# A change to a kernel

A Trainium2 kernel in Tile. Each change is traced through the code before it is run; then its result is given, and at the end why.

## The inputs

From the reference program:

~~~python
D_MODEL = 1024
BATCH = 1
SEQ = 256
DEPTH = 1
N_META = 16
ATTN_HEADS = 4
ATTN_HEAD_DIM = 64
ATTN_VALUE_DIM = 2 * ATTN_HEAD_DIM
ATTN_WIDTH = ATTN_HEADS * ATTN_VALUE_DIM
CONV_WIDTH = D_MODEL - ATTN_WIDTH
CONV_K = 3
MIX_WIDTH = ATTN_WIDTH + CONV_WIDTH
IN_PROJ_WIDTH = 3 * ATTN_WIDTH + 3 * CONV_WIDTH
N_EXPERTS = 16
EC_CAPACITY_FACTOR = 2
D_FF_EXPERT = 2 * D_MODEL
ROPE_THETA = 10000.0
Q_BLOCK = 128
NORM_EPS = 1e-6
N_BRANCHES = 4
BRANCH_WIDTH = 512
D_FF = 4 * D_MODEL
DN_HEADS = 4
DN_HEAD_DIM = 128
DN_CONV = 4
DN_CHUNK = 64
MLA_HEADS = 4
MLA_Q_RANK = 256
MLA_KV_RANK = 128
MLA_NOPE = 128
MLA_ROPE = 64
MLA_V = 128
MLA_QK_DIM = MLA_NOPE + MLA_ROPE
SG_GROUPS = 4
SG_GROUP_DIM = 128
SG_CHUNK = 128
FOX_HEADS = 4
FOX_HEAD_DIM = 128
D_IN = sum(IN_SPLITS)
_drawn_inputs = setup_inputs
def setup_inputs(seed=0):
    out = dict(first_inputs(seed))
    for name, value in second_inputs(seed + 1).items():
        if name != "x":
            out[name + "_2"] = value
    return out
def setup_inputs(seed=0):
    import zlib
    import numpy as np
    out = dict(_drawn_inputs(seed))
    spreads = {}
    factors = {'lambda_q1': 8.0,
     'attn_subln_g': 3.729,
     'ffn_norm_g': 3.964,
     'mla_q_norm_g_2': 6.351,
     'mla_kv_norm_g_2': 3.432,
     'mla_qk_q_g_2': 6.075,
     'mla_qk_k_g_2': 6.016,
     'fox_q_norm_g_2': 4.181,
     'fox_k_norm_g_2': 4.613,
     'dn_out_norm_g_2': 3.466,
     'sg_v_norm_g_2': 4.938,
     'sg_b_s_2': 3.411}
    for name, (base, spread) in spreads.items():
        noise = np.random.default_rng([zlib.crc32(name.encode()), seed]).standard_normal(out[name].shape)
        drawn = base * np.exp(spread * noise) if base else spread * noise
        out[name] = __import__('jax').numpy.asarray(drawn.astype(out[name].dtype))
    for name, factor in factors.items():
        out[name] = (out[name] * factor).astype(out[name].dtype)
    return out
~~~

## The kernel

This version passes the check below. Parts that the changes do not touch are left out, as marked.

~~~python
from contextlib import ExitStack
import numpy as np
import concourse.bass as bass
import concourse.tile as tile
from concourse import mybir
F32 = mybir.dt.float32
F32R = mybir.dt.float32r
BF = mybir.dt.bfloat16
I32 = mybir.dt.int32
AF = mybir.ActivationFunctionType
ALU = mybir.AluOpType
AX = mybir.AxisListType
# ... lines 13 to 54 left out
    g.raws = [ctx.enter_context(tc.tile_pool(name="raw", bufs=g.RAWB))]
    g.slots, g.nchunk = g.raws[:1], -1
    g.wh = ctx.enter_context(tc.tile_pool(name="wh", bufs=g.HB))
# ... lines 58 to 80 left out
def chunk(g, src, a, b, cols=False):
# ... lines 82 to 84 left out
    r = pool.tile([128, 2048], F32, tag="raw", name="raw")
# ... lines 86 to 95 left out
    for x in xs:
        aa, bb = x.shape[1], x.shape[2]
        h = g.wh.tile([128, 1024], F32R, tag="wh", name="wh")[:, : aa * bb].rearrange("p (a b) -> p a b", a=aa)
        l = g.wl.tile([128, 1024], F32R, tag="wl", name="wl")[:, : aa * bb].rearrange("p (a b) -> p a b", a=aa)
# ... lines 100 to 111 left out
def block1(g):
    tc, nc, I = g.tc, g.nc, g.I
    with ExitStack() as c1:
# ... lines 115 to 133 left out
        pA = cA.enter_context(tc.tile_pool(name="pA", bufs=1))
        ps = cA.enter_context(tc.tile_pool(name="psA", bufs=2, space=PSUM))
        pt = cA.enter_context(tc.tile_pool(name="psT", bufs=2, space=PSUM))
# ... lines 137 to 160 left out
            p = pt.tile([128, 512], F32, tag="pt", name="ptx")
# ... lines 162 to 168 left out
        pA = cA.enter_context(tc.tile_pool(name="pA2", bufs=1))
        wA = cA.enter_context(tc.tile_pool(name="wA", bufs=2))
        w3 = cA.enter_context(tc.tile_pool(name="w3", bufs=3))
        qT = pA.tile([128, 4, L1], F32, name="qT")
        kT = pA.tile([128, 4, L1], F32, name="kT")
# ... lines 174 to 181 left out
            r = pt.tile([128, 512], F32, tag="pt", name="rope_r")
# ... lines 183 to 187 left out
        def attend(h):
            for i, (rows, col) in enumerate(TT):
                s = pz.tile([128, 2, 512], F32, tag="pz", name="scores")
                for j in range(2):
                    nc.tensor.matmul(
                        s[:rows, j, :L1],
                        qT[64 * j : 64 * j + 64, h, col : col + rows],
                        kT[64 * j : 64 * j + 64, h, :],
# ... lines 196 to 215 left out
                p = pt.tile([128, 512], F32, tag="pt", name="aT_p")
# ... lines 217 to 238 left out
            p = pt.tile([128, 512], F32, tag="pt", name="mixT_p")
# ... lines 240 to 250 left out
            q = pt.tile([128, 512], F32, tag="pt", name="v_p")
# ... lines 252 to 269 left out
        for kd, hf in order:
            base = kinds[kd] + hf * 256
            wh, wl = chunk(g, I["w_in"][0][:, base : base + 256].rearrange("(k p) f -> p k f", p=128), 8, 256, cols=True)
            for j in range(2):
# ... lines 274 to 280 left out
                if kd == "q":
                    rope(qT[:, b], p, 0.125)
                elif kd == "k":
                    rope(kT[:, b], p, 1.0)
# ... lines 285 to 307 left out
        pt = c1.enter_context(tc.tile_pool(name="psR", bufs=4, space=PSUM))
# ... lines 309 to 331 left out
            p = pt.tile([128, 512], F32, tag="pt", name="xT_p")
# ... lines 333 to 351 left out
            p = pt.tile([128, 512], F32, tag="pt", name="h_p")
            pm = pt.tile([128, 512], F32, tag="pt", name="hm_p")
# ... lines 354 to 364 left out
        if g.dbg and "h1" in g.dbg:
            nc.sync.dma_start(g.dbg["h1"][0:16], xin[2][0:16])
            for i in range(2):
                nc.sync.dma_start(g.dbg["h1"][16 + i * 128 : 144 + i * 128], g.h[:, i])
# ... lines 369 to 390 left out
        affT_p = pt.tile([128, 512], F32, tag="pt", name="affT_p")
# ... lines 392 to 404 left out
        p = pt.tile([128, 512], F32, tag="pt", name="sel_p")
# ... lines 406 to 410 left out
        pp = pt.tile([128, 512], F32, tag="pt", name="pos_p")
# ... lines 412 to 435 left out
        ml = slice(32, 48)
        nc.vector.scalar_tensor_tensor(
            g.hm[ml], xin[2][ml], r[ml, 2:3], g.hm[ml].bitcast(F32), op0=ALU.mult, op1=ALU.subtract
# ... lines 439 to 483 left out
    tc, nc, I = g.tc, g.nc, g.I
# ... lines 485 to 585 left out
def params2(g, pool, tmp):
    nc, I = g.nc, g.I
# ... lines 588 to 622 left out
    q.fqg = kvec("fox_q_norm_g_2", 1)
    q.fkg = kvec("fox_k_norm_g_2", 1)
# ... lines 625 to 633 left out
def params2_calc(g, q, pw):
    nc = g.nc
    msc = 192 ** -0.5
    for t, c in ((q.cw, 0.5), (q.og, 0.5), (q.gq, msc), (q.gqr, msc), (q.fqg, 128 ** -0.5)):
# ... lines 638 to 671 left out
def block2(g, q):
    tc, nc, I = g.tc, g.nc, g.I
    TS = [slice(0, 128), slice(128, 256)]
    with ExitStack() as c0:
# ... lines 676 to 681 left out
        pj = cP.enter_context(tc.tile_pool(name="pj2", bufs=3, space=PSUM))
        pt = cP.enter_context(tc.tile_pool(name="pt2", bufs=2, space=PSUM))
# ... lines 684 to 688 left out
                p = ptp.tile([128, 512], F32, tag="pt", name="nT_p")
# ... lines 690 to 725 left out
        def launch(gen):
            live.append(gen)
            return gen
        def drain(gen):
            if gen in live:
                live.remove(gen)
            for _ in gen:
                pass
        def proj_A(col, n, done, ticks=2):
            for c in range(0, n, 256):
                wh, wl = chunk(g, W[:, col + c : col + c + 256].rearrange("(k p) f -> p k f", p=128), 8, 256, cols=True)
                for j in range(2):
                    p = pj.tile([128, 512], F32, tag="pj", name="pA_p")
                    o = p[:, :256]
                    js = slice(j * 128, j * 128 + 128)
                    for k in range(8):
                        nc.tensor.matmul(o, wh[:, k, js], xh[:, k], start=(k == 0), stop=False)
                        nc.tensor.matmul(o, wh[:, k, js], xl[:, k], start=False, stop=False)
                        nc.tensor.matmul(o, wl[:, k, js], xh[:, k], start=False, stop=(k == 7))
                    done(c // 128 + j, o)
                    tick(ticks)
        def proj_B(col, n):
            ps = [pj.tile([128, 512], F32, tag="pj", name="pB_p") for _ in range(2)]
# ... lines 749 to 764 left out
        pD = c1.enter_context(tc.tile_pool(name="pD", bufs=1))
        pS = c1.enter_context(tc.tile_pool(name="pS", bufs=1))
        w2 = c1.enter_context(tc.tile_pool(name="w2", bufs=2))
        def new_branch():
            return (
                pb.tile([128, 4, 256], F32R, tag="brh", name="brh"),
                pb.tile([128, 4, 256], F32R, tag="brl", name="brl"),
            )
        def slot(tag, shape, dt=F32):
            return pS.tile(shape, dt, tag=tag, name="s" + tag)
# ... lines 775 to 786 left out
            p = pt.tile([128, 512], F32, tag="pt", name="hT_p")
# ... lines 788 to 797 left out
            nc.scalar.activation(m, m, AF.Exp, scale=-1.0)
            nc.vector.tensor_scalar(m, m, 1.0, None, op0=ALU.add)
            nc.scalar.activation(m, m, AF.Ln)
            nc.vector.tensor_scalar(dst, x, sign, 0.0, op0=ALU.mult, op1=ALU.max)
            nc.vector.tensor_tensor(dst, dst, m, op=ALU.add)
        qT = pD.tile([128, 4, 256], F32, tag="sC", name="dn_qT")
        kT = pD.tile([128, 4, 256], F32, tag="sA", name="dn_kT")
        vT = pD.tile([128, 4, 256], F32, tag="sB", name="dn_vT")
        def conv_silu(dst, blk, p):
            u = w2.tile([128, 259], F32, tag="dnu", name="dn_u")
            nc.gpsimd.memset(u[:, 0:3], 0.0)
            nc.scalar.activation(u[:, 3:], p, AF.Copy)
            c = w2.tile([128, 256], F32, tag="c1k", name="dn_c")
            nc.vector.tensor_scalar(c, u[:, 0:256], q.cw[:, 0, blk : blk + 1], None, op0=ALU.mult)
            for tap in (1, 2, 3):
                nc.vector.scalar_tensor_tensor(
                    c, u[:, tap : tap + 256], q.cw[:, tap, blk : blk + 1], c, op0=ALU.mult, op1=ALU.add
                )
            nc.scalar.activation(dst, c, AF.Tanh)
            nc.vector.scalar_tensor_tensor(dst, dst, 1.0, c, op0=ALU.add, op1=ALU.mult)
        abk = [pD.tile([128, 456], F32, name=f"abk{t}") for t in range(2)]
        od = [None]
        def delta():
            gg = pD.tile([128, 2, 4], F32, name="dn_g")
            beta = pD.tile([128, 2, 4], F32, name="dn_beta")
            nea = pD.tile([128, 4], F32, name="dn_nea")
            nc.scalar.activation(nea, q.alog, AF.Exp)
            for t in range(2):
                y = sm.tile([128, 4], F32, tag="dny", name="dn_y")
                nc.vector.tensor_tensor(y, abk[t][:, 0:4], q.dtb, op=ALU.add)
                soft(gg[:, t], y, 1.0, 4)
                nc.vector.scalar_tensor_tensor(gg[:, t], gg[:, t], -1.0, nea, op0=ALU.mult, op1=ALU.mult)
                nc.scalar.activation(beta[:, t], abk[t][:, 4:8], AF.Tanh, scale=0.5)
            nc.vector.tensor_scalar(beta, beta, 0.5, 0.5, op0=ALU.mult, op1=ALU.add)
            yield
            gp = pt.tile([128, 512], F32, tag="pt", name="g_p")
            for t in range(2):
                nc.tensor.matmul(gp[:, t * 4 : t * 4 + 4], q.bt, gg[:, t], start=True, stop=True)
                nc.tensor.matmul(gp[:, 8 + t * 4 : 12 + t * 4], q.bo, gg[:, t], start=True, stop=True)
                for c in range(2):
                    at = 16 + 8 * t + 4 * c
                    nc.tensor.matmul(gp[:, at : at + 4], q.half[:, c], gg[:, t], start=True, stop=True)
            gcs = pD.tile([128, 2, 4], F32, name="gcs")
            nc.vector.tensor_copy(gcs, v4(gp[:, 0:8], 2))
            egc = pD.tile([128, 2, 4], F32, name="egc")
            nc.scalar.activation(egc, v4(gp[:, 0:8], 2), AF.Exp)
            ekd = pD.tile([128, 2, 4], F32, name="ekd")
            nc.vector.tensor_tensor(ekd, v4(gp[:, 8:16], 2), gcs, op=ALU.subtract)
            nc.scalar.activation(ekd, ekd, AF.Exp)
            glb = pD.tile([128, 4, 4], F32, name="glb")
            nc.scalar.activation(glb, v4(gp[:, 16:32], 4), AF.Exp)
            bw = pD.tile([128, 2, 4], F32, name="bw")
            nc.vector.tensor_tensor(bw, beta, egc, op=ALU.mult)
            yield
            khT = pD.tile([128, 2, 4, 128], F32, name="khT")
            kw = pD.tile([128, 2, 4, 128], F32, name="kw")
            kd = pD.tile([128, 2, 4, 128], F32, name="kd")
            vb = pD.tile([128, 2, 4, 128], F32, name="vb")
            def mk(tag):
                return pD.tile([128, 4, 128], F32, tag=tag, name="d" + tag)
            def four(fn, nm):
                p = pd.tile([128, 512], F32, tag="pd", name=nm)
                for h in range(4):
                    l, r = fn(h)
                    nc.tensor.matmul(p[:, h * 128 : h * 128 + 128], l, r, start=True, stop=True)
                return v4(p)
            def four_T(fn, nm):
                p = pd.tile([128, 512], F32, tag="pd", name=nm)
                for h in range(4):
                    nc.tensor.transpose(p[:, h * 128 : h * 128 + 128], fn(h), g.ident)
                return v4(p)
            for t in range(2):
                p = four_T(lambda h: kT[:, h, TS[t]], "k_p")
                kh = heads("kh")
                r = row_rstd(p, 4, 128, 1.0)
                nc.vector.tensor_tensor(kh, p, hb(r), op=ALU.mult)
                yield
                nc.vector.tensor_tensor(kw[:, t], kh, hb(bw[:, t]), op=ALU.mult)
                nc.gpsimd.tensor_tensor(kd[:, t], kh, hb(ekd[:, t]), op=ALU.mult)
                p = four_T(lambda h: kh[:, h], "kh_p")
                nc.scalar.activation(khT[:, t], p, AF.Copy)
                yield
                p = four_T(lambda h: vT[:, h, TS[t]], "v_p")
                nc.vector.tensor_tensor(vb[:, t], p, hb(beta[:, t]), op=ALU.mult)
                yield
            qsq = pD.tile([128, 4, 256], F32, tag="sA", name="q_sq")
            nc.scalar.activation(qsq, qT, AF.Square)
            qp = pt.tile([128, 512], F32, tag="pt", name="qss_p")
            for t in range(2):
                for h in range(4):
                    nc.tensor.matmul(
                        qp[:, t * 4 + h : t * 4 + h + 1], qsq[:, h, TS[t]], q.ones[:, 0:1], start=True, stop=True
                    )
            rq = rstd(g, sm, qp[:, 0:8], 128, 8, 1.0, tag="rq")
            cq = pD.tile([128, 2, 4], F32, name="cq")
            nc.vector.tensor_scalar(cq, v4(rq[:, 0:8], 2), 128 ** -0.5, None, op0=ALU.mult)
            yield
            MM = pD.tile([128, 2, 4, 128], F32, tag="sA", name="dn_MM")
            M32, M64 = MM[:, 0], MM[:, 1]
            for t in range(2):
                dg = mk("e0")
                nc.gpsimd.tensor_tensor(dg, mb(g.ident), hb(gcs[:, t]), op=ALU.mult)
                R = pd.tile([128, 512], F32, tag="pd", name="R_p")
                nc.tensor.matmul(R, q.ones, dg.rearrange("p h c -> p (h c)"), start=True, stop=True)
                er = mk("e1")
                nc.scalar.activation(er, v4(R), AF.Exp)
                df = mk("e0")
                nc.vector.tensor_tensor(df, v4(R), hb(gcs[:, t]), op=ALU.subtract)
                yield
                D, DT = mk("e2"), mk("e3")
# ... lines 908 to 911 left out
                G = four(lambda h: (khT[:, t, h], khT[:, t, h]), "G_p")
# ... lines 913 to 918 left out
                A = four(lambda h: (khT[:, t, h], qT[:, h, TS[t]]), "A_p")
                nc.vector.tensor_tensor(khT[:, t], A, DT, op=ALU.mult)
                nc.vector.tensor_tensor(qT[:, :, TS[t]], qT[:, :, TS[t]], er, op=ALU.mult)
# ... lines 922 to 964 left out
                pw = four(lambda h: (kw[:, t, h], X[:, h]), "w_p")
                nc.scalar.activation(vb[:, t], pu, AF.Copy)
                nc.vector.tensor_copy(kw[:, t], pw)
                yield
            o_all = pD.tile([128, 2, 4, 128], F32, tag="sB", name="dn_o")
            od[0] = o_all
            S = None
            for c in range(4):
                t, ro = c // 2, slice(64 * (c % 2), 64 * (c % 2) + 64)
                cs = slice(64 * c, 64 * c + 64)
                vn = mk("e2" if c % 2 else "e3")
                if S is None:
                    nc.vector.tensor_copy(vn[ro], vb[ro, t])
                else:
                    p = pd.tile([128, 512], F32, tag="pd", name="wS_p")
                    for h in range(4):
                        nc.tensor.matmul(
                            p[ro, h * 128 : h * 128 + 128], kw[:, t, h, ro], S[:, h], start=True, stop=True
                        )
                    nc.vector.tensor_tensor(vn[ro], vb[ro, t], v4(p)[ro], op=ALU.subtract)
                    yield
                if c < 3:
                    p = pd.tile([128, 512], F32, tag="pd", name="dS_p")
                    for h in range(4):
                        nc.tensor.matmul(
                            p[:, h * 128 : h * 128 + 128], kd[ro, t, h], vn[ro, h], start=True, stop=True
# ... lines 991 to 999 left out
                for h in range(4):
                    hs = slice(h * 128, h * 128 + 128)
                    if S is not None:
                        nc.tensor.matmul(p[ro, hs], qT[:, h, cs], S[:, h], start=True, stop=False)
                    nc.tensor.matmul(p[ro, hs], khT[ro, t, h, ro], vn[ro, h], start=(S is None), stop=True)
# ... lines 1005 to 1009 left out
        def dn_out(br):
            bh, bl = br
            for t in range(2):
                o = od[0][:, t]
# ... lines 1014 to 1018 left out
                p = pt.tile([128, 512], F32, tag="pt", name="dnT_p")
                for h in range(4):
                    nc.tensor.transpose(p[:, h * 128 : h * 128 + 128], y[:, h], g.ident)
                nc.scalar.activation(bh[:, :, TS[t]], v4(p), AF.Copy, scale=q.og)
                nc.vector.scalar_tensor_tensor(
                    bl[:, :, TS[t]], v4(p), q.og, bh[:, :, TS[t]].bitcast(F32), op0=ALU.mult, op1=ALU.subtract
                )
                yield
        def attention(qk, vv, bias, br):
            bh, bl = br
            for h in range(4):
                es = []
                for t in range(2):
                    n = 128 * (t + 1)
                    s = pd.tile([128, 512], F32, tag="pd", name="s_p")
                    pairs = qk(h)
                    for i, (a, b) in enumerate(pairs):
                        nc.tensor.matmul(
                            s[:, :n], a[:, TS[t]], b[:, :n], start=(i == 0), stop=(i == len(pairs) - 1)
                        )
                    e = w2.tile([128, 256], F32, tag="c1k", name="at_e")
                    m = sm.tile([128, 1], F32, tag="at_m", name="at_m")
                    nc.vector.tensor_tensor_reduce(e[:, :n], s[:, :n], bias(t, h), 1.0, -3.0e38, ALU.add, ALU.max, m)
                    nc.vector.tensor_scalar(m, m, -1.0, None, op0=ALU.mult)
                    l = sm.tile([128, 1], F32, tag="at_l", name="at_l")
                    nc.scalar.activation(e[:, :n], e[:, :n], AF.Exp, bias=m, accum_out=l)
                    nc.vector.reciprocal(l, l)
                    nc.vector.tensor_scalar(e[:, :n], e[:, :n], l, None, op0=ALU.mult)
                    es.append(e)
                yield
                pp = pt.tile([128, 512], F32, tag="pt", name="pT_p")
                nc.tensor.transpose(pp[:, 0:128], es[0][:, 0:128], g.ident)
                nc.tensor.transpose(pp[:, 128:256], es[1][:, 0:128], g.ident)
                nc.tensor.transpose(pp[:, 256:384], es[1][:, 128:256], g.ident)
                pT = w2.tile([128, 384], F32, tag="pT", name="pT")
                nc.scalar.activation(pT, pp[:, 0:384], AF.Copy)
                yield
                o = pd.tile([128, 512], F32, tag="pd", name="oT_p")
                nc.tensor.matmul(o[:, 0:128], vv(0, h), pT[:, 0:128], start=True, stop=True)
                nc.tensor.matmul(o[:, 128:256], vv(0, h), pT[:, 128:256], start=True, stop=False)
                nc.tensor.matmul(o[:, 128:256], vv(1, h), pT[:, 256:384], start=False, stop=True)
                nc.scalar.activation(bh[:, h], o[:, :256], AF.Copy)
                nc.vector.tensor_tensor(bl[:, h], o[:, :256], bh[:, h].bitcast(F32), op=ALU.subtract)
                yield
        def rope(dst, src, n, t):
            cs = mb(q.cos[:, t], n)
            sn = mb(q.sin[:, t], n)
            a, b = src[:, :, 0:32], src[:, :, 32:64]
            for lo, x, y, op in ((0, a, b, ALU.subtract), (32, b, a, ALU.add)):
                tm = pS.tile([128, n, 32], F32, tag=f"rtm{n}", name="r_tm")
                d = dst[:, :, lo : lo + 32]
                nc.vector.tensor_tensor(d, x, cs, op=ALU.mult)
                nc.vector.tensor_tensor(tm, y, sn, op=ALU.mult)
                nc.vector.tensor_tensor(d, d, tm, op=op)
        ml = Ctx()
        def latent_c():
            ml.cTh = slot("vn", [128, 3, 256], F32R)
            ml.cTl = slot("gu", [128, 3, 256], F32R)
            for t in range(2):
                y = heads("ml_y").rearrange("p h c -> p (h c)")[:, :384]
                ss = sm.tile([128, 2], F32, tag="ml_ss", name="ml_ss")
                src = abk[t][:, 8:392]
                nc.scalar.activation(y[:, 0:256], src[:, 0:256], AF.Square, accum_out=ss[:, 0:1])
                nc.scalar.activation(y[:, 256:], src[:, 256:], AF.Square, accum_out=ss[:, 1:2])
                nc.vector.tensor_scalar(ss[:, 0:1], ss[:, 0:1], 0.5, None, op0=ALU.mult)
                r = rstd(g, sm, ss, 128, 2, 128, tag="ml_r")
                nc.vector.tensor_scalar(y[:, 0:256], src[:, 0:256], r[:, 0:1], None, op0=ALU.mult)
                nc.vector.tensor_scalar(y[:, 256:], src[:, 256:], r[:, 1:2], None, op0=ALU.mult)
                yield
                p = pt.tile([128, 512], F32, tag="pt", name="cT_p")
                for j in range(3):
                    nc.tensor.transpose(p[:, j * 128 : j * 128 + 128], y[:, j * 128 : j * 128 + 128], g.ident)
                for j in range(3):
                    gn = q.mq[:, j : j + 1] if j < 2 else q.mkv
                    o = p[:, j * 128 : j * 128 + 128]
                    nc.scalar.activation(ml.cTh[:, j, TS[t]], o, AF.Copy, scale=gn)
                    nc.vector.scalar_tensor_tensor(
                        ml.cTl[:, j, TS[t]], o, gn, ml.cTh[:, j, TS[t]].bitcast(F32), op0=ALU.mult, op1=ALU.subtract
                    )
                yield
        def latent_q():
            ml.qnT = slot("fq", [128, 4, 256])
            ml.qrT = slot("fB0", [128, 2, 256])
            wh, wl = chunk(g, I["mla_w_uq_2"][0].rearrange("(k p) f -> p k f", p=128), 2, 768)
            for t in range(2):
                qs = pS.tile([128, 4, 192], F32, tag="ml_q", name="ml_q")
                for i, (a, b) in enumerate(((0, 384), (384, 768))):
                    p = pj.tile([128, 512], F32, tag="pj", name="uq_p")
                    o = p[:, : b - a]
                    for k in range(2):
                        nc.tensor.matmul(o, ml.cTh[:, k, TS[t]], wh[:, k, a:b], start=(k == 0), stop=False)
                        nc.tensor.matmul(o, ml.cTh[:, k, TS[t]], wl[:, k, a:b], start=False, stop=False)
                        nc.tensor.matmul(o, ml.cTl[:, k, TS[t]], wh[:, k, a:b], start=False, stop=(k == 1))
                    nc.scalar.activation(qs[:, 2 * i : 2 * i + 2], o.rearrange("p (h c) -> p h c", h=2), AF.Copy)
                r = row_rstd(qs, 4, 192, 192)
                nc.vector.tensor_tensor(
                    qs, qs, r.rearrange("p (h o) -> p h o", o=1).to_broadcast([128, 4, 192]), op=ALU.mult
                )
                qr = w2.tile([128, 4, 64], F32, tag="c1k", name="ml_qr")
                nc.vector.tensor_tensor(qr, qs[:, :, 128:192], mb(q.gqr), op=ALU.mult)
                qr2 = w2.tile([128, 4, 64], F32, tag="c1k", name="ml_qr2")
                rope(qr2, qr, 4, t)
                heads_T(ml.qnT, qs[:, :, 0:128], q.gq, TS[t])
                heads_T(ml.qrT, qr2.rearrange("p (a b) c -> p a (b c)", b=2), None, TS[t])
                yield
        def latent_k():
            ml.knT = slot("fk", [128, 4, 256])
            ml.krT = slot("fB1", [128, 2, 256])
            ml.vv = slot("fv", [128, 2, 4, 128])
            wh, wl = chunk(g, I["mla_w_ukv_2"][0].rearrange("(k p) f -> p k f", p=128), 1, 1024)
            for t in range(2):
                kn = heads("ml_kn")
                for i in range(2):
                    p = pj.tile([128, 512], F32, tag="pj", name="ukv_p")
                    ns = slice(i * 512, i * 512 + 512)
                    nc.tensor.matmul(p, ml.cTh[:, 2, TS[t]], wh[:, 0, ns], start=True, stop=False)
                    nc.tensor.matmul(p, ml.cTh[:, 2, TS[t]], wl[:, 0, ns], start=False, stop=False)
                    nc.tensor.matmul(p, ml.cTl[:, 2, TS[t]], wh[:, 0, ns], start=False, stop=True)
                    pv = p.rearrange("p (h b c) -> p h b c", h=2, b=2)
                    nc.scalar.activation(kn[:, 2 * i : 2 * i + 2], pv[:, :, 0], AF.Copy)
                    nc.vector.tensor_copy(ml.vv[:, t, 2 * i : 2 * i + 2], pv[:, :, 1])
                kr = abk[t][:, 392:456]
                y = pS.tile([128, 64], F32, tag="kr_y", name="kr_y")
                s1_ = sm.tile([128, 1], F32, tag="krss", name="kr_ss")
                nc.scalar.activation(y, kr, AF.Square, accum_out=s1_)
                ss = sm.tile([128, 4], F32, tag="knss", name="kn_ss")
                sq = sq_tile(128)
                for h in range(4):
                    nc.scalar.activation(sq, kn[:, h], AF.Square, accum_out=ss[:, h : h + 1])
                nc.vector.tensor_scalar(ss, ss, s1_, None, op0=ALU.add)
                r = rstd(g, sm, ss, 128, 4, 192, tag="knr")
                nc.vector.tensor_tensor(kn, kn, hb(r), op=ALU.mult)
                y = pS.tile([128, 64], F32, tag="kr_y", name="kr_g")
                nc.vector.tensor_tensor(y, kr, q.gkr, op=ALU.mult)
                y2 = pS.tile([128, 64], F32, tag="kr_y2", name="kr_y2")
                rope(y2.rearrange("p (o c) -> p o c", o=1), y.rearrange("p (o c) -> p o c", o=1), 1, t)
                k4 = w2.tile([128, 4, 64], F32, tag="c1k", name="ml_k4")
                nc.vector.tensor_tensor(
                    k4, mb(y2), r.rearrange("p (h o) -> p h o", o=1).to_broadcast([128, 4, 64]), op=ALU.mult
                )
                heads_T(ml.knT, kn, q.gk, TS[t])
                heads_T(ml.krT, k4.rearrange("p (a b) c -> p a (b c)", b=2), None, TS[t])
                yield
        def latent():
            yield from latent_c()
            yield from latent_q()
            yield from latent_k()
        def ml_qk(h):
            o = slice(64 * (h % 2), 64 * (h % 2) + 64)
            return [(ml.qnT[:, h], ml.knT[:, h]), (ml.qrT[o, h // 2], ml.krT[o, h // 2])]
        fx = Ctx()
        fx.q = slot("fq", [128, 4, 256])
        fx.k = slot("fk", [128, 4, 256])
        fx.v = slot("fv", [128, 2, 4, 128])
        lf = pD.tile([128, 2, 4], F32, name="lf")
        def fox_qk(col, dst, gn):
            ps = proj_B(col, 512)
            for t in range(2):
                s = heads("fx_s")
                p = v4(ps[t])
                r = row_rstd(p, 4, 128, 128)
                nc.vector.tensor_tensor(s, p, hb(r), op=ALU.mult)
                heads_T(dst, s, gn, TS[t])
        def fox_v():
            ps = proj_B(4552, 256)
            for t in range(2):
                nc.scalar.activation(fx.v[:, t, 0:2], v4(ps[t][:, :256], 2), AF.Copy)
            ps = proj_B(4808, 260)
            for t in range(2):
                nc.scalar.activation(fx.v[:, t, 2:4], v4(ps[t][:, :256], 2), AF.Copy)
                y = sm.tile([128, 4], F32, tag="dny", name="fx_y")
                nc.vector.tensor_tensor(y, ps[t][:, 256:260], q.fb, op=ALU.add)
                soft(lf[:, t], y, -1.0, 4)
        def forget(br):
            cp = pt.tile([128, 512], F32, tag="pt", name="cum_p")
            nc.tensor.matmul(cp[:, 0:4], q.tri, lf[:, 0], start=True, stop=True)
            nc.tensor.matmul(cp[:, 4:8], q.ones, lf[:, 0], start=True, stop=False)
            nc.tensor.matmul(cp[:, 4:8], q.tri, lf[:, 1], start=False, stop=True)
            nF = pD.tile([128, 2, 4], F32, name="nF")
            nc.vector.tensor_copy(nF, v4(cp[:, 0:8], 2))
            yield
            B = [slot("fB0", [128, 4, 128]), slot("fB1", [128, 4, 256])]
            for ct in range(2):
                dg = heads("fdg")
                nc.gpsimd.tensor_tensor(dg, mb(g.ident), hb(nF[:, ct]), op=ALU.mult)
                p = pd.tile([128, 512], F32, tag="pd", name="nF_p")
                nc.tensor.matmul(p, q.ones, dg.rearrange("p h c -> p (h c)"), start=True, stop=True)
                for t in range(ct, 2):
                    d = B[t][:, :, ct * 128 : ct * 128 + 128]
                    nc.vector.tensor_tensor(d, v4(p), hb(nF[:, t]), op=ALU.subtract)
                    if t == ct:
                        nc.gpsimd.tensor_tensor(d, d, mb(q.cm), op=ALU.add)
                yield
            yield from attention(
                lambda h: [(fx.q[:, h], fx.k[:, h])], lambda t, h: fx.v[:, t, h], lambda t, h: B[t][:, h], br
            )
        def gelu(dst, x, y):
            nc.scalar.activation(y, x, AF.Square)
            nc.vector.tensor_scalar(y, y, 4 * 0.044715, 1.0, op0=ALU.mult, op1=ALU.add)
            nc.vector.tensor_tensor(y, y, x, op=ALU.mult)
            nc.scalar.activation(y, y, AF.Tanh, scale=float(2 * np.sqrt(2 / np.pi)))
            nc.vector.scalar_tensor_tensor(dst, y, 1.0, x, op0=ALU.add, op1=ALU.mult)
        sg = Ctx()
        def spatial_v():
            sg.v = slot("vn", [128, 2, 4, 128])
            ps = proj_B(3016, 512)
            for t in range(2):
                s = heads("sg_s").rearrange("p h c -> p (h c)")
                nc.scalar.activation(s, ps[t], AF.Copy, scale=0.5)
                gelu(sg.v[:, t].rearrange("p h c -> p (h c)"), s, sq_tile(512))
                r = row_rstd(sg.v[:, t], 4, 128, 128)
                nc.vector.tensor_tensor(sg.v[:, t], sg.v[:, t], hb(r), op=ALU.mult)
        def spatial_u():
            sg.u = slot("gu", [128, 4, 256])
            def done(b, p):
                s = w2.tile([128, 259], F32, tag="dnu", name="sg_us")[:, :256]
                nc.scalar.activation(s, p, AF.Copy, scale=0.5)
                gelu(sg.u[:, b], s, w2.tile([128, 256], F32, tag="c1k", name="sg_y"))
            proj_A(2504, 512, done)
        def spatial(br):
            bh, bl = br
            for gi in range(4):
                p = pt.tile([128, 512], F32, tag="pt", name="sgm_p")
                for t in range(2):
                    nc.tensor.matmul(p[:, TS[t]], sg.v[:, t, gi], q.wsT[:, gi], start=True, stop=True)
                s = w2.tile([128, 256], F32, tag="c1k", name="sg_o")
                for t in range(2):
                    nc.vector.scalar_tensor_tensor(
                        s[:, TS[t]], p[:, TS[t]], q.sgn[:, gi : gi + 1], q.sgb[:, gi * 128 : gi * 128 + 128],
                        op0=ALU.mult, op1=ALU.add,
                    )
                nc.vector.tensor_tensor(s, s, sg.u[:, gi], op=ALU.mult)
                nc.scalar.activation(bh[:, gi], s, AF.Copy)
                nc.vector.tensor_tensor(bl[:, gi], s, bh[:, gi].bitcast(F32), op=ALU.subtract)
                yield
        def merge(i, br, place):
            bh, bl = br
            gts = {}
            def gates(dq):
                def gdone(b, p):
                    s = pga.tile([128, 256], F32, tag="gate", name="gate")
                    nc.scalar.activation(s, p, AF.Tanh, scale=0.5)
                    gts[dq * 2 + b] = s
                proj_A(5068 + i * 1024 + dq * 256, 256, gdone)
            def branch(dq):
                wh, wl = chunk(
                    g, I["w_branch_2"][0, i, :, dq * 256 : dq * 256 + 256].rearrange("(k p) f -> p k f", p=128), 4, 256, cols=True
                )
                for j in range(2):
                    js = slice(j * 128, j * 128 + 128)
                    p = pj.tile([128, 512], F32, tag="pj", name="wb_p")
                    o = p[:, :256]
                    for k in range(4):
                        nc.tensor.matmul(o, wh[:, k, js], bh[:, k], start=(k == 0), stop=False)
                        nc.tensor.matmul(o, wh[:, k, js], bl[:, k], start=False, stop=False)
                        nc.tensor.matmul(o, wl[:, k, js], bh[:, k], start=False, stop=(k == 3))
                    b = dq * 2 + j
                    d, gt = mg[:, b], gts[b]
                    if place == "first":
                        nc.vector.scalar_tensor_tensor(d, gt, 1.0, o, op0=ALU.add, op1=ALU.mult)
                    else:
                        nc.vector.scalar_tensor_tensor(gt, gt, 1.0, o, op0=ALU.add, op1=ALU.mult)
                        nc.gpsimd.tensor_tensor(d, d, gt, op=ALU.add)
                    if place == "last":
                        a, b = (m[dq // 2][:, dq % 2 * 2 + j] for m in (mh, ml2))
                        nc.scalar.activation(a, d, AF.Copy, scale=0.5)
                        nc.vector.scalar_tensor_tensor(b, d, 0.5, a.bitcast(F32), op0=ALU.mult, op1=ALU.subtract)
                tick()
            gates(0)
            for dq in range(4):
                if dq < 3:
                    gates(dq + 1)
                branch(dq)
        def dbg(n, br):
            if g.dbg and n in g.dbg:
                f = pga.tile([128, 4, 256], F32, tag="dbg", bufs=1, name="dbg_" + n)
                nc.vector.tensor_tensor(f, br[0].bitcast(F32), br[1].bitcast(F32), op=ALU.add)
                nc.sync.dma_start(g.dbg[n].rearrange("(k p) t -> p k t", p=128), f)
        ab = proj_B(2048, 456)
# ... lines 1298 to 1328 stand in the diff
        for t in range(2):
            th = sq_tile(512)
            nc.scalar.activation(th, ps[t], AF.Tanh, scale=0.5)
            zs[t] = zz[:, t]
            nc.vector.scalar_tensor_tensor(zs[t], th, 1.0, ps[t], op0=ALU.add, op1=ALU.mult)
        drain(t_ml)
        dbg("ob", bb)
        ba = new_branch()
        t_do = launch(dn_out(ba))
        merge(1, bb, "")
        drain(t_do)
        dbg("oa", ba)
        mh = [slot(s, [128, 4, 256], F32R) for s in ("fq", "fk")]
        ml2 = [slot(s, [128, 4, 256], F32R) for s in ("fv", "gu")]
        merge(0, ba, "last")
        cP.close()
        with ExitStack() as c3:
            po = c3.enter_context(tc.tile_pool(name="po", bufs=1, space=PSUM))
            acc = [[po.tile([128, 512], F32, name=f"wo2_{t}{n}") for n in range(2)] for t in range(2)]
            for kc in range(4):
                wh, wl = chunk(
                    g, I["w_out_2"][0, kc * 256 : kc * 256 + 256].rearrange("(k p) f -> p k f", p=128), 2, 1024
                )
                order = [(t, n, kk) for kk in range(2) for t in range(2) for n in range(2)]
                if kc == 3:
                    order.sort()
                for t, n, kk in order:
                    ns = slice(n * 512, n * 512 + 512)
                    o = acc[t][n]
                    K = kc * 2 + kk
                    a, b = (m[K // 4][:, K % 4, TS[t]] for m in (mh, ml2))
                    nc.tensor.matmul(o, a, wh[:, kk, ns], start=(K == 0), stop=False)
                    nc.tensor.matmul(o, a, wl[:, kk, ns], start=False, stop=False)
                    nc.tensor.matmul(o, b, wh[:, kk, ns], start=False, stop=(K == 7))
                    if K == 7:
                        d = g.h[:, t, ns]
                        nc.vector.tensor_tensor(d, o, d, op=ALU.add)
        c1.close()
        if g.dbg and "x3" in g.dbg:
            for t in range(2):
                nc.sync.dma_start(g.dbg["x3"][TS[t]], g.h[:, t])
        with ExitStack() as c4:
            p4 = c4.enter_context(tc.tile_pool(name="p4", bufs=1))
            w4 = c4.enter_context(tc.tile_pool(name="w4", bufs=5))
            pj = c4.enter_context(tc.tile_pool(name="pj4", bufs=2, space=PSUM))
            ptn = c4.enter_context(tc.tile_pool(name="pt4", bufs=2, space=PSUM))
            po = c4.enter_context(tc.tile_pool(name="po4", bufs=1, space=PSUM))
            fh = p4.tile([128, 8, 256], F32R, name="fh")
            fl = p4.tile([128, 8, 256], F32R, name="fl")
            hn = []
            for t in range(2):
                ss = sm.tile([128, 1], F32, tag="nss", name="nss")
                y = p4.tile([128, 1024], F32, name=f"hn{t}")
                nc.scalar.activation(y, g.h[:, t], AF.Square, accum_out=ss)
                r = rstd(g, sm, ss, 128, 1, 1024, tag="nrs")
                nc.vector.tensor_scalar(y, g.h[:, t], r, None, op0=ALU.mult)
                hn.append(y)
            to_T(hn, q.n2, fh, fl, ptn)
            acc = [[po.tile([128, 512], F32, name=f"ff2_{t}{n}") for n in range(2)] for t in range(2)]
            def ff1(f):
                wh, wl = chunk(g, I["w_ff1_2"][0, :, f * 256 : f * 256 + 256].rearrange("(k p) f -> p k f", p=128), 8, 256, cols=True)
                hs = []
                for j in range(2):
                    js = slice(j * 128, j * 128 + 128)
                    p = pj.tile([128, 512], F32, tag="pj", name="ff1_p")
# ... lines 1394 to 1428 left out
def body(tc, I, out, dbg=None, hin=None, nexp=NE, rawb=3, extra=5):
    g = Ctx()
    g.tc, g.nc, g.I, g.out, g.dbg, g.NEXP, g.RAWB, g.BRB = tc, tc.nc, I, out, dbg, nexp, rawb, 1
    with ExitStack() as ctx:
# ... lines 1433 to 1451 left out
        if dbg and "h2" in dbg:
            for i in range(2):
                g.nc.sync.dma_start(dbg["h2"][i * 128 : (i + 1) * 128], g.h[:, i])
# ... lines 1455 to 1468 left out
    arrays, I = {}, {}
# ... lines 1470 to 1472 left out
        I[name] = nc.dram_tensor(f"in_{name}_dram", a.shape, mybir.dt.from_np(a.dtype), kind="ExternalInput").ap()
# ... lines 1474 to 1478 left out
~~~

## The check

Each version is built for the chip and then run in the instruction-level simulator with its race detector on. The run must end, and the outputs must be finite and agree with the reference within bounds. A version can fail by a data race, a semaphore race, a deadlock, NaN or inf, wrong values, a read of memory that it has not written, or a refusal by the build. The simulator fills memory that was never written with NaN and refuses most reads of bytes that still belong to an earlier tile. Tile gives a tile its slot at its first write; tiles of one tag take their slots in the order in which the code first writes them, while other ready work may be reordered; a deadlock over slots is found when the kernel is built.

## Change 1, to the kernel above

~~~diff
--- before.py
+++ after.py
@@ -1298,31 +1298,31 @@
         for t in range(2):
             nc.scalar.activation(abk[t], ab[t][:, :456], AF.Copy)
         proj_A(512, 512, lambda b, p: conv_silu(kT[:, b], 4 + b, p))
-        fox_qk(3528, fx.q, q.fqg)
+        spatial_v()
         proj_A(1024, 512, lambda b, p: conv_silu(vT[:, b], 8 + b, p))
-        fox_qk(4040, fx.k, q.fkg)
+        spatial_u()
         proj_A(0, 512, lambda b, p: conv_silu(qT[:, b], b, p))
         t_dn = launch(delta())
+        bc = new_branch()
+        t_sg = launch(spatial(bc))
+        fox_qk(3528, fx.q, q.fqg)
+        fox_qk(4040, fx.k, q.fkg)
         fox_v()
+        drain(t_sg)
+        dbg("oc", bc)
         bd = new_branch()
         t_fx = launch(forget(bd))
-        spatial_v()
-        spatial_u()
-        bc = new_branch()
-        t_sg = launch(spatial(bc))
-        drain(t_sg)
+        t_ml = launch(latent())
+        merge(2, bc, "first")
         drain(t_fx)
         dbg("od", bd)
-        dbg("oc", bc)
-        t_ml = launch(latent())
-        merge(3, bd, "first")
         drain(t_ml)
         bb = new_branch()
         mk2 = pS.tile([128, 256], F32, tag="ml_q", name="mk2")
         nc.gpsimd.memset(mk2[:, 0:128], 0.0)
         nc.gpsimd.tensor_copy(mk2[:, 128:], q.cm)
         t_ml = launch(attention(ml_qk, lambda t, h: ml.vv[:, t, h], lambda t, h: (q.cm if t == 0 else mk2), bb))
-        merge(2, bc, "")
+        merge(3, bd, "")
         drain(t_dn)
         ps = proj_B(1536, 512)
         zz = slot("vn", [128, 2, 512])
~~~

### Trace

1. Hunk lines in order. `spatial_v()` and `spatial_u()` replace the two early `fox_qk` calls, so tags "vn" and "gu" are written first. After `t_dn = launch(delta())`, `bc` and `t_sg = launch(spatial(bc))` appear, followed by both `fox_qk` calls and `fox_v` (tags "fq", "fk", "fv"). `drain(t_sg)` and `dbg("oc", bc)` move up. `bd` and `t_fx` follow. `t_ml = launch(latent())` now comes before `drain(t_fx)`, with `merge(2, bc, "first")` between them. `merge(3, bd, "")` comes after the latent attention is launched.

2. Are sg.v and sg.u complete before `spatial` reads them? `spatial_v()` writes both t halves. `spatial_u()` writes blocks 0 to 3 through `done`, and both calls end before `launch(spatial(bc))`. fx.q, fx.k, fx.v and lf are likewise complete before `launch(forget(bd))`. No unwritten operand appears.

3. Is the merge arithmetic preserved? The first call must assign mg and the others add. `merge(2, bc, "first")` assigns all 8 blocks, `merge(3, bd, "")` adds, and `merge(1, bb, "")` and `merge(0, ba, "last")` are unchanged. The gate column and weight index follow `i`, and bc and bd keep theirs. Only the order of the sums differs.

4. Branch tiles: bc is read until the end of merge 2 while bd is written, then bb is written while bd is read. At most two are live, as before. The buffer count of `pb` is not printed, so nothing is rested on it.

5. Slots of `latent_c` in pS: `pS = ...bufs=1`, so each tag holds one tile. ml.cTh takes "vn" from sg.v and ml.cTl takes "gu" from sg.u. Their last readers lie in `spatial`, ended by `drain(t_sg)`. These two hand-overs are sound.

6. Slots of `latent_q`: `ml.qnT = slot("fq", ...)` and `ml.qrT = slot("fB0", ...)`. The previous holders are fx.q and B[0], both read by `attention` inside `forget`. The old code had `drain(t_fx)` above `launch(latent())`; the new code has both generators live through merge 2. Which segment of each meets the other?

7. Segments of `forget`: 1 cum, 2 and 3 the two ct trips, then three per head. Head 0 is 4 (scores), 5 (`pT_p`), 6 (output); head 1 is 7 to 9; head 2 is 10 to 12; head 3 is 13 to 15. The last read of fx.q and of B[0] is in segment 13. Segments of `latent`: `latent_c` is 1 to 4, and segment 5 is `latent_q` at t = 0, with `heads_T(ml.qnT, ...)` then `heads_T(ml.qrT, ...)`.

8. Ticks in merge 2: `gates` runs four times with two blocks of `tick(2)`, making 16 units, plus one `tick()`, two units more, in each of four `branch` calls, making 24. The body of `tick` is left out. If one unit moves one of three live generators in turn, each gets about 8 advances. If one unit moves all, each gets up to 24. Either way latent reaches segment 5 when forget is near segment 5 or 6, far from 13. Only a `tick` that exhausts the oldest generator first would keep forget wholly ahead.

9. Does an early trace of the qnT write merely wait? Its slot comes free only after head 3's scores, which may be scheduled ahead if their own slots allow. `heads_T` transposes into `pt.tile(..., tag="pt", name="hT_p")`, and that pool is `name="pt2", bufs=2`. The qnT tile holds one pt slot because its evacuation has no "fq" slot. The qrT tile holds the second because its evacuation has no "fB0" slot.

10. Forget's next `pp = pt.tile(... name="pT_p")` (head 1's, for instance) comes later in tag order and finds both pt slots held. Without it the `es` tiles of that head are never released. They use tag "c1k" in `w2` with `bufs=2`, so the next head's `at_e` tiles have no slot and head 3's scores cannot run. Therefore fx.q and B[0] stay held and qnT and qrT wait for ever. The cycle is fq/fB0 → pt → c1k → fq/fB0.

11. Could something else free pt? delta, if it needs a pt tile, only joins the waiters. merge itself uses pj, which frees nothing in the cycle. `drain(t_fx)` after the merge only emits the blocked remainder.

12. Does it show as a race or stale read instead? Tile makes the slot reuse wait on the old tile's accessors, so the fault appears as waiting, not as corruption.

13. Weighing: data flow and sums hold. The early `launch(latent())` forms a slot cycle under any interleaving tick, and the build would find it. The remaining doubt is the unseen `tick`. The forecast is a deadlock.

Verdict before the run: it deadlocks (chance of passing: 21 in 100).

### Result

The version deadlocked.

~~~text
DeadlockException: Deadlock detected!
Tile kr_y2_13893 (needed by I-13895, InstTensorTensor from kernel.py::1070) is waiting for a slot of tag 'kr_y2' (without tag= or offset=, a tile's tag is its name) of pool 'pS' (bufs=1); all of that tag's slots are held by kr_y2_13788.
Tile r_tm_13898 (needed by I-13900, InstTensorTensor from kernel.py::1071) is waiting for a slot of tag 'rtm1' of pool 'pS' (bufs=1); all of that tag's slots are held by r_tm_13894.
Tile sfq_13493 (needed by I-13549, InstActivation from kernel.py::794) is waiting for a slot of tag 'fq' of pool 'pS' (bufs=1); all of that tag's slots are held by sfq_11491.
Tile sfB0_13494 (needed by I-13553, InstActivation from kernel.py::792) is waiting for a slot of tag 'fB0' of pool 'pS' (bufs=1); all of that tag's slots are held by sfB0_13220.
Tile mk2_13986 (needed by I-13987, InstMemset from kernel.py::1322) is waiting for a slot of tag 'ml_q' of pool 'pS' (bufs=1); all of that tag's slots are held by ml_q_13603.
Tile hT_p_13642 (needed by I-13643, InstMatmult from kernel.py::789) is waiting for a slot of tag 'pt' of pool 'pt2' (bufs=2); all of that tag's slots are held by hT_p_13544, hT_p_13550.
Tile at_e_13703 (needed by I-13705, InstCustomDveAnt from kernel.py::1041) is waiting for a slot of tag 'c1k' of pool 'w2' (bufs=2); all of that tag's slots are held by at_e_13693, ml_qr2_13633.
Tile sfv_13751 (needed by I-13764, InstTensorCopy from kernel.py::1139) is waiting for a slot of tag 'fv' of pool 'pS' (bufs=1); all of that tag's slots are held by sfv_11493.
Tile wh_14096 (needed by I-14098, InstActivation from kernel.py::100) is waiting for a slot of tag 'wh' (without tag= or offset=, a tile's tag is its name) of pool 'wh' (bufs=3); all of that tag's slots are held by wh_13754, wh_13991, wh_13995.
Tile ukv_p_13870 (needed by I-13871, InstMatmult from kernel.py::1134) is waiting for a slot of tag 'pj' of pool 'pj2' (bufs=3); all of that tag's slots are held by ukv_p_13759, ukv_p_13765, ukv_p_13864.
[cut]
~~~

## Trying a fix

Steps 9 and 10 found it: hT_p_13544 and hT_p_13550 hold both pt slots, waiting for sfq_11491 and sfB0_13220. One correction to step 10: at_e_13703 lacks a c1k slot held by at_e_13693 and latent's ml_qr2_13633, not by a whole es pair. The message is cut.

~~~diff
--- before.py
+++ after.py
@@ -1312,10 +1312,11 @@
         dbg("oc", bc)
         bd = new_branch()
-        t_fx = launch(forget(bd))
-        t_ml = launch(latent())
+        def fox_latent():
+            yield from forget(bd)
+            yield from latent()
+        t_ml = launch(fox_latent())
         merge(2, bc, "first")
-        drain(t_fx)
+        drain(t_ml)
         dbg("od", bd)
-        drain(t_ml)
         bb = new_branch()
         mk2 = pS.tile([128, 256], F32, tag="ml_q", name="mk2")
~~~

One chained generator writes all of forget before latent, so every pt and c1k tile that releases sfq_11491 and sfB0_13220 precedes latent's tiles in tag order. Merge 2 still overlaps both, and bd stays live for dbg and merge 3. The risk is a new phase against delta over pd or the left-out heads helper; forget and latent each already ran beside delta, so a pass is likely. Chance of passing: 84 in 100.

The patched version passed the check.

The run confirms that the build now orders every slot and the outputs agree; the patched version was not run on a chip. The patch cures the fault. It gives up stepping `latent` alongside `forget`, and holds `latent_c` back too, which needs neither `fq` nor `fB0`.

"Merge 2 still overlaps both" guesses at the left-out `tick`: merge 2 gives 24 units and `forget` alone has 15 segments, so `latent` may first advance in `drain(t_ml)`. "Each already ran beside delta" rests on `tick` too, since how far `delta` had come is not printed.

## Why change 1 failed

A one-slot tag passes on only after the last accessor of its old tile, so work that waits for it, or that queues behind such work, must not hold the last slots that the old tile's readers still need. Before the change `drain(t_fx)` stood above `launch(latent())`, so all of `forget` was written before any tile of `latent`.

On a chip. The build stops while the instructions are being ordered, so no program exists and nothing reaches a chip.

The trace in hindsight. Steps 6 and 9 decided it: `fq` and `fB0` still held, and the two t=0 transposes filling `pt`.

Step 10 has the right loop but a false link in "the next head's `at_e` tiles have no slot". The printed head already has one tile and stops at its second, because `ml_qr2_13633` keeps its `c1k` slot until its transpose, which needs a `pt` slot. The `pt` waiter printed is an `hT_p` tile, not the `pT_p` tile of the step.

Step 7's segments (scores at 4, 7, 10, 13) and step 8's 16 + 8 = 24 hold on recount. Step 8's pacing and step 13's "under any interleaving tick" rest on the left-out `tick`; the failing run settles only that this one interleaves enough. The patched version removes the interleaving of these two generators whatever `tick` does.

To carry over. When a reorder makes two generators live together, list the tags on which the later one must wait for slots of the earlier. Then check whether the work that waits on those tags, or queues behind it, holds the last PSUM or scratch slots that the earlier one needs to release them.
